# A change to a kernel

A Trainium2 kernel in raw Bass. Each change is traced through the code before it is run; then its result is given, and at the end why.

## The inputs

From the reference program:

~~~python
D_MODEL = 1024
BATCH = 1
SEQ = 512
DEPTH = 1
DEC_BATCH = 8
DEC_SEQ = 4
PAST_LEN = 2048
PAGE_SIZE = 128
A_HEADS = 8
A_HEAD_DIM = 64
A_WIDTH = A_HEADS * A_HEAD_DIM
MOBA_BLOCK = 256
MOBA_TOPK = 3
Q_BLOCK = 128
REL_BUCKETS = 32
REL_MAX_DIST = 128
G_HEADS = 4
G_KEY_DIM = D_MODEL // 2
G_VAL_DIM = D_MODEL
G_DK = G_KEY_DIM // G_HEADS
G_DV = G_VAL_DIM // G_HEADS
G_GATE_RANK = 16
G_GATE_NORMALIZER = 16.0
G_CHUNK = 32
N_GROUPS = 4
EXPERTS_PER_GROUP = 8
N_EXPERTS = N_GROUPS * EXPERTS_PER_GROUP
EXPERT_TOPK = 2
EXPERT_HIDDEN = 512
MOE_BLOCK = 128
EPS = 1e-6
IN_SIZES = (A_WIDTH, A_WIDTH, A_WIDTH, G_KEY_DIM, G_KEY_DIM, G_VAL_DIM, G_VAL_DIM, G_GATE_RANK, D_MODEL, D_MODEL)
IN_WIDTH = sum(IN_SIZES)
kernel_name = 'hybrid_moba_gla_hmoe_decode_step'
~~~

The reference program's inputs, by name, type and shape:

~~~text
x_prompt: float32 [1, 512, 1024]
x_sample: float32 [8, 4, 1024]
c_prompt: float32 [1, 1024]
c_sample: float32 [8, 1024]
cache_k: float32 [1, 160, 128, 8, 64]
cache_v: float32 [1, 160, 128, 8, 64]
state_gla: float32 [1, 8, 4, 128, 256]
page_table: int32 [8, 16]
rel_bias: float32 [32, 8]
norm1_g: float32 [1, 1024]
norm2_g: float32 [1, 1024]
w_ada: float32 [1, 1024, 6144]
b_ada: float32 [1, 6144]
w_in: float32 [1, 1024, 6672]
w_gk2: float32 [1, 16, 512]
b_gk: float32 [1, 512]
q_norm_g: float32 [1, 64]
k_norm_g: float32 [1, 64]
o_norm_g: float32 [1, 256]
w_branch_a: float32 [1, 512, 1024]
w_branch_b: float32 [1, 1024, 1024]
w_out: float32 [1, 1024, 1024]
w_router_group: float32 [1, 1024, 4]
b_router_group: float32 [1, 4]
w_router_expert: float32 [1, 1024, 32]
b_router_expert: float32 [1, 32]
w_exp_gate: float32 [1, 32, 1024, 512]
w_exp_up: float32 [1, 32, 1024, 512]
w_exp_down: float32 [1, 32, 512, 1024]
~~~

## The kernel

This version passes the check below. Parts that the changes do not touch are left out, as marked.

~~~python
from contextlib import ExitStack
import numpy as np
import concourse.bass as bass
from concourse import mybir
ALU = mybir.AluOpType
ACT = mybir.ActivationFunctionType
F32 = mybir.dt.float32
I32 = mybir.dt.int32
U32 = mybir.dt.uint32
AX = mybir.AxisListType
P = 128
D = 1024
KD = D // P
SEQ, DEC_B, DEC_T = 512, 8, 4
NS = DEC_B * DEC_T
NT = SEQ + NS
PT = SEQ // P
TILES = [(t * P, P) for t in range(PT)] + [(SEQ, NS)]
HALF = NT // 2
PAST, PAGE = 2048, 128
PAGES = PAST // PAGE
AH, AD = 8, 64
AW = AH * AD
PAIRS = AH // 2
# ... lines 25 to 29 left out
RANK = 16
# ... lines 31 to 34 left out
NG, EPG, NE = 4, 8, 32
CAP = 64
MORE = 2 * NT // CAP - 1
EB = NE + MORE
EDGES = -(-NT // CAP) - 1
EPS = 1e-6
NEG = -1e30
OFF = dict(qa=0, ka=AW, va=2 * AW, qg=3 * AW, kg=3 * AW + 512, vg=3 * AW + 1024, og=3 * AW + 2048,
           gk=3 * AW + 3072, ga=3 * AW + 3088, gb=3 * AW + 4112)
# ... lines 44 to 50 stand in the diff
    i = np.arange(P)
    c["ident"] = np.eye(P)
    c["ones"] = np.ones((P, P))
# ... lines 54 to 71 left out
    tok = i[:, None] + P * np.arange(PT + 1)[None, :]
# ... lines 73 to 82 left out
    at, cols = {}, 0
    for k, v in c.items():
        at[k] = (cols, v.shape[0], v.shape[1])
# ... lines 86 to 92 left out
def layer_kernel(nc, x_prompt, x_sample, c_prompt, c_sample, cache_k, cache_v, state_gla, page_table,
# ... lines 94 to 97 left out
    with ExitStack() as ctx:
        def sb(name, shape, dt=F32):
            return ctx.enter_context(nc.sbuf_tensor(name, shape, dt))
# ... lines 101 to 104 left out
        y_dram = nc.dram_tensor("expert_rows", [CAP * EB, D], F32, kind="Internal").ap()
        KEPT = CONST_AT["bucket_hot"][0]
        cst = sb("cst", [P, KEPT])
        def const(name):
            o, r, w = CONST_AT[name]
            return cst[0:r, o:o + w]
        ident, ones = const("ident"), const("ones")
        ring = sb("ring", [P, RING, UNIT])
        xT = sb("xT", [P, KD, NT])
        hT = sb("hT", [P, KD, NT])
# ... lines 115 to 118 left out
        wgk = sb("wgk", [P, KD, RANK])
# ... lines 120 to 123 left out
        rbfar = sb("rbfar", [P, AH])
        st = sb("stats", [P, 256])
        far_s = sb("far_s", [P, 1])
        ps = ctx.enter_context(nc.psum_tensor("ps", [P, 8, 512], F32))
        def carve(base, *sizes):
            out = []
            for n in sizes:
                out.append(work[:, base:base + n])
                base += n
            assert base <= WORK, base
            return out
        def grid(v, n):
            return v.rearrange("p (a b) -> p a b", a=n)
        o_aT = grid(work[:, 0:PAIRS * NT], PAIRS)
        o_gT = grid(work[:, 2176:2176 + KD * NT], KD)
        def wide(w, rows=P):
# ... lines 140 to 142 left out
        S = {}
        def s(name):
            if name not in S:
                S[name] = sem(name)
            return S[name]
        slot_sem = [sem(f"slot{i}_landed") for i in range(RING)]
        page_sem = [sem(f"pages{i}_landed") for i in range(RING)]
# ... lines 150 to 156 stand in the diff
            stream.append((slot_count[SLOT_ORDER[n]], pieces, used))
            return n
        def slot(n):
            return ring[:, SLOT_ORDER[n], :]
        def previous(n):
            return max((m for m in range(n) if SLOT_ORDER[m] == SLOT_ORDER[n]), default=None)
        def columns(w, lo, n, cols, at=0, k=KD):
# ... lines 164 to 172 left out
        PAGED = {}
        for what in ("k", "v"):
# ... lines 175 to 177 left out
        GLA = []
        for h in range(GH):
            a = block((s("v_ps"), 3 * h + 3), (w_in[0], OFF["qg"] + GDK * h, GDK, 0, KD), (w_in[0], OFF["kg"] + GDK * h, GDK, KD * GDK, KD),
                      (w_in[0], OFF["vg"] + GDV * h, GDV, 2 * KD * GDK, KD))
            b = block((s("og_ps"), 3 * h + 3), (w_in[0], OFF["og"] + GDV * h, GDV, 0, KD))
            GLA.append((a, b))
        MERGE = [block((s("pb_ps"), t + 1), (w_in[0], OFF["ga"] + P * t, P, 0, KD), (w_in[0], OFF["gb"] + P * t, P, KD * P, KD),
# ... lines 185 to 190 stand in the diff
            pe.wait_ge(slot_sem[SLOT_ORDER[n]], stream[n][0])
            if isinstance(stream[n][1], tuple):
                paged = [m for m in PAGED.values() if SLOT_ORDER[m] == SLOT_ORDER[n] and m <= n]
                pe.wait_ge(page_sem[SLOT_ORDER[n]], 16 * PAGES // 4 * len(paged))
# ... lines 195 to 202 left out
        def done(name):
            return next(once_sem[e] for e in ONCE if name in ONCE[e]), 1
        def after(name):
# ... lines 206 to 212 stand in the diff
            def __call__(self, eng, ins):
                ins.then_inc(self.sem, 1)
                self.n += 1
                eng.wait_ge(self.sem, self.n)
        dve_chain, act_chain = Chain("dve_own"), Chain("act_own")
        bias_stage, x_tok, sq, var, rstd, rbw, crow, vrow, hot = carve(
# ... lines 219 to 251 stand in the diff
        v_g, og, kend, state, att = grid(v_g, 5), grid(og, 5), grid(kend, 5), grid(state, 2), grid(att, 2)
        state_s, on_ = grid(state_s, DEC_B), grid(on_, 2)
        states = [state[:, 0, :], state[:, 1, :], e_end[:, 0:GDV], e_end[:, GDV:2 * GDV]]
        kend_m = grid(la, DEC_B)[0:NS]
# ... lines 256 to 262 left out
        wr, lg, one1, one2, both = carve(13600, KD * (NG + NE), 5 * (NG + NE), 5 * NE, 5 * NE, 5 * NE)
# ... lines 264 to 266 left out
        one1, one2, both = grid(one1, 5), grid(one2, 5), grid(both, 5)
# ... lines 268 to 273 left out
        yb = [xflat[:, D * (i + 1):D * (i + 2)] for i in range(3)] + carve(12288, D, D)
        xs = [hflat[0:CAP, D * i:D * i + D] for i in range(2)] + [h2_tok[0:CAP, i, :] for i in range(2)]
        xsT = [hflat[:, 2 * D + 512 * i:2 * D + 512 * i + 512] for i in range(2)]
# ... lines 277 to 283 stand in the diff
        dest_i = sb("dest_i", [P, 2, 5], I32)
        row_i = sb("row_i", [P, 2, 5], I32)
# ... lines 286 to 293 stand in the diff
        def bc(v, shape):
            return v.broadcast_to(shape)
        def further_blocks(eng, body):
            eng.wait_ge(*after("more_ready"))
            count = eng.value_load(more_i[0:1, MORE:MORE + 1], min_val=0, max_val=MORE)
# ... lines 299 to 303 left out
        sample = slice(SEQ, NT)
        own_lower8, own_lower4 = const("lower_index"), const("lower_index4")
        blk = ctx.enter_context(nc.Block())
        def load_pages(eng, n, pieces, which, sems):
            what, i = pieces
            cache = cache_k if what == "k" else cache_v
            for q in which:
                pg = 8 * i + q
                at = (4 * (pg // (4 * PAGES)) + pg % 4) * PAGES + pg // 4 % PAGES
                page = eng.value_load(ptab[0:1, at:at + 1], min_val=0, max_val=cache.shape[1] - 1)
                src = cache[0, bass.DynSlice(page, 1)].rearrange("a t h d -> (a t) (h d)")
                eng.dma_start(slot(n)[:, AW * q:AW * q + AW], src).then_inc(sems[SLOT_ORDER[n]], 16)
        @blk.sync
        def _(sp):
            sp.dma_start(x_tok[0:NS, PT, :], x_sample.rearrange("b t d -> (b t) d")).then_inc(s("x_in"), 16)
            sp.dma_start(x_tok[:, 0:PT, :], x_prompt[0].rearrange("(i p) d -> p i d", p=P)).then_inc(s("x_in"), 16)
# ... lines 320 to 325 stand in the diff
                else:
                    for dst, src in pieces:
                        sp.dma_start(dst, src).then_inc(slot_sem[SLOT_ORDER[n]], 16)
            def expert_blocks(e, par, before, expert=None):
                which = bass.DynSlice(e if expert is None else expert, 1)
                for m, w in enumerate((w_exp_gate, w_exp_up)):
                    at = 3 * par + m
                    sp.wait_ge(*(stream[BEFORE_EXPERTS[at]][2] if before is None else (s("gate_up"), before + 1)))
                    src = w[0, which].rearrange("a (p k) c -> p (a k c)", k=KD)
                    sp.dma_start(slot(at), src).then_inc(slot_sem[at], 16)
                at = 3 * par + 2
                sp.wait_ge(*(stream[BEFORE_EXPERTS[at]][2] if before is None else (s("down"), before + 1)))
                src = w_exp_down[0, which].rearrange("a (h q j) c -> q (a h) (j c)", h=2, j=2)
                sp.dma_start(grid(slot(at), 2), src).then_inc(slot_sem[at], 16)
            def rows_stored(e, r):
                sp.wait_ge(s("ye_ready"), e + 1)
                rows = y_dram.rearrange("(r b) (h c) -> h b r c", b=EB, h=2)
                for h in range(2):
                    dst = rows[h][bass.DynSlice(e, 1)].rearrange("a r c -> (a r) c")
                    sp.dma_start(dst, ye[r][CAP * h:CAP * h + CAP, :]).then_inc(s(f"ye_out{r}"), 16)
# ... lines 346 to 362 left out
        def _(pool):
            minus_half = const("minus_half")
            def rows(v, n):
# ... lines 366 to 378 left out
            for j in range(4):
                src = bass.AP(tensor=bias_dram.tensor, offset=P - 1, ap=[[P * TAB, AH], [TAB - 1, DEC_T], [1, PAGE + DEC_T]])
                pool.dma_start(near_s[32 * j:32 * j + 32, :], src).then_inc(s("near_s_in"), 16)
                src = bass.AP(tensor=bias_dram.tensor, offset=0, ap=[[P * TAB, AH], [TAB, DEC_T], [1, 1]])
                pool.dma_start(far_s[32 * j:32 * j + 32, :], src, allow_slow_non_contiguous=True).then_inc(s("near_s_in"), 16)
# ... lines 384 to 386 left out
            pool.dma_start(near, src).then_inc(s("near_in"), 16)
            for m in range(NORMED + 1):
# ... lines 389 to 395 left out
                if y >= SPQ:
                    pool.wait_ge(s("qk_tok"), m)
                    i = y - SPQ - 1
# ... lines 399 to 416 stand in the diff
                else:
                    pool.wait_ge(s("oa_taken"), 2)
# ... lines 419 to 423 left out
                for i, (_, T) in enumerate(TILES):
# ... lines 425 to 427 left out
                    pool.tensor_tensor(st[0:T, c + 1:c + 2], st[0:T, c:c + 1], minus_half[0:T, 0:1], ALU.pow).then_inc(s("o_rstd"), 1)
# ... lines 429 to 431 left out
                pool.wait_ge(s("state_s_new"), DEC_B * (h + 1))
# ... lines 433 to 475 left out
        def _(act):
# ... lines 477 to 502 left out
            act.activation(rstd, var, ACT.Sqrt).then_inc(*done("rstd_ready"))
            act.wait_ge(s("mod_set"), 1)
# ... lines 505 to 508 left out
            for n in range(QKV_TILES):
                act.wait_ge(s("pj"), n + 1)
                if n < NORMED:
# ... lines 512 to 514 left out
                    act.activation(tok_sq[T, :], ps[T, n % 4, :], ACT.Square).then_inc(s("qk_sq"), 1)
                    if n == SPQ:
# ... lines 517 to 522 stand in the diff
                    c = 32 + 4 * (x % 2)
                    act.wait_ge(s("sc_max"), x + 1)
                    act.activation(sc_p[:, x % 3, 0:n], sc_p[:, x % 3, 0:n], ACT.Exp, bias=st[:, c:c + 1],
                                   accum_out=st[:, c + 1:c + 2]).then_inc(s("sc_exp"), 1)
                if x >= 2:
                    y = x - 2
                    act.wait_ge(s("p_tr"), y + 1)
# ... lines 530 to 567 stand in the diff
            act.activation(halves(gkT[0:RANK, :]), wide(2, RANK), ACT.Copy).then_inc(*done("gk_ready"))
            for h in range(GH):
# ... lines 570 to 583 left out
                act.activation(e_end, e_end, ACT.Exp).then_inc(s("e_end"), 1)
                for i, (_, T) in enumerate(TILES):
                    act.wait_ge(s("v_ps"), 3 * h + i // 2 + 1)
                    act.activation(v_g[0:T, i, :], ps[0:T, i // 2, GDV * (i % 2):GDV * (i % 2) + GDV], ACT.Copy).then_inc(s("vg_ready"), 1)
# ... lines 588 to 593 left out
                def squares(i):
# ... lines 595 to 599 left out
                    act.activation(junk[0:T, :], ps[0:T, i % 2, 0:GDV], ACT.Square,
                                   accum_out=st[0:T, 60:61]).then_inc(s("o_sq"), 1)
# ... lines 602 to 679 left out
        def _(dve):
# ... lines 681 to 695 left out
            def mod_set(lo, hi, a):
                flat_mod = mod[:, :, :, :].rearrange("p a k c -> p (a k) c")
                link(dve.tensor_tensor(flat_mod[:, lo:hi, :], grid(ps[:, 4, 9 * lo:9 * hi], hi - lo),
                                       bc(vT[:, lo:hi].unsqueeze(2), [P, hi - lo, DEC_B + 1]), ALU.add))
                dve.scalar_tensor_tensor(gain[:, a, :, :], mod[:, 3 * a + 1, :, :], 1.0,
                                         bc(vT[:, 48 + 8 * a:56 + 8 * a].unsqueeze(2), [P, KD, DEC_B + 1]), ALU.add, ALU.mult)\
                   .then_inc(s("mod_set"), 1)
                dve.wait_ge(s("mod_set"), a + 1)
# ... lines 704 to 741 left out
            for m in range(NORMED + 1):
# ... lines 743 to 748 left out
                if m:
# ... lines 750 to 754 left out
                        dve.tensor_copy(kT[:, :, sample], v[:, :, NS:2 * NS]).then_inc(s("qk_T"), 1)
                    else:
                        i = y if y < SPQ else y - SPQ - 1
                        dst = qT if y < SPQ else kT
                        dve.tensor_copy(dst[:, :, P * i:P * i + P], grid(ps[:, 6 + y % 2, :], PAIRS)).then_inc(s("qk_T"), 1)
                if ada_after(m) is not None:
                    mod_taken(ada_after(m))
                if m < NORMED:
# ... lines 763 to 767 left out
                    dve.tensor_tensor(v(T), grid(ps[T, m % 4, :], AH), bc(st[T, c + 8:c + 16].unsqueeze(2), [n, AH, AD]),
                                      ALU.mult).then_inc(s("pj_free"), 1)
                    dve.wait_ge(s("pj_free"), m + 1)
                    if m == SPQ:
                        dve.tensor_tensor(v(s_q), v(s_q), bc(qkg[s_q, 0, :].unsqueeze(1), [NS, AH, AD]), ALU.mult)
                        dve.tensor_tensor(v(s_k), v(s_k), bc(qkg[s_k, 1, :].unsqueeze(1), [NS, AH, AD]), ALU.mult).then_inc(s("qk_tok"), 1)
                    else:
# ... lines 775 to 817 stand in the diff
                    rows = slice(64 * odd, 64 * odd + 64)
# ... lines 819 to 828 stand in the diff
                link(dve.tensor_reduce(gate, grid(logit[:, 0:PAST], NBLK), AX.X, ALU.add))
                c0, c1 = grid(cmp8[:, 0, 0:64], 8), grid(cmp8[:, 1, 0:64], 8)
                gi, gj = bc(gate.unsqueeze(1), [P, 8, 8]), bc(gate.unsqueeze(2), [P, 8, 8])
                link(dve.tensor_tensor(c0, gi, gj, ALU.is_equal))
                link(dve.tensor_tensor(c0, c0, grid(own_lower8, 8), ALU.mult))
                link(dve.tensor_tensor(c1, gi, gj, ALU.is_gt))
                link(dve.tensor_tensor(c0, c0, c1, ALU.add))
                link(dve.tensor_reduce(comb, c0, AX.X, ALU.add))
                link(dve.tensor_scalar(comb, comb, float(TOPK), NEG, ALU.is_ge, ALU.mult))
                near_part = logit[:, PAST - PAGE:PAST]
                link(dve.scalar_tensor_tensor(near_part, near_part, comb[:, 7:8], near_s[:, 0:PAGE], ALU.add, ALU.add))
                link(dve.tensor_scalar(comb, comb, far_s[:, 0:1], None, ALU.add))
                v = grid(logit[:, 0:PAST - BLK], NBLK - 1)
                dve.tensor_tensor(v, v, bc(comb[:, 0:7].unsqueeze(2), [P, NBLK - 1, BLK]), ALU.add)
# ... lines 843 to 860 stand in the diff
            dve.memset(gkT, 1.0).then_inc(*done("gk_ones"))
            link(dve.memset(q_mask, 0.0))
# ... lines 863 to 1080 left out
            pg, den = st5(144), st5(128)
# ... lines 1082 to 1112 left out
        def _(pe):
            def mm(out, lhsT, rhs, start, stop, **k):
                return pe.matmul(out, lhsT, rhs, start=start, stop=stop, **k)
            def product(w, lhs, rhs, K, rows=P):
                for half in range(2):
                    for k in range(K):
                        last = mm(ps[0:rows, 2 * w + half, 0:HALF], lhs(k), rhs(k)[:, HALF * half:HALF * half + HALF], k == 0, k == K - 1)
                return last
            def turn(out, v):
                n = v.shape[0]
                return pe.transpose(out, v, ident[0:n, 0:n])
            def mod_turned(i):
                pe.wait_ge(s("mod_rows"), i + 1)
                for j in range(4):
                    at = 9 * (4 * i + j)
# ... lines 1128 to 1187 left out
            for n in range(QKV_TILES):
# ... lines 1189 to 1210 left out
                if 1 <= n <= NORMED:
                    y = n - 1
                    pe.wait_ge(s("qk_tok"), y + 1)
                    if y >= 2:
                        pe.wait_ge(s("qk_T"), y - 1)
# ... lines 1216 to 1218 left out
                    else:
                        for a in range(PAIRS):
                            last = turn(ps[:, 6 + y % 2, P * a:P * a + P], tok[:, y % 2, P * a:P * a + P])
                    last.then_inc(s("qk_tr"), 1)
                if n >= 2 and ada_after(n - 1) is not None:
# ... lines 1224 to 1231 stand in the diff
                    rows = slice(64 * (h % 2), 64 * (h % 2) + 64)
# ... lines 1233 to 1239 stand in the diff
                    if y >= 2:
                        pe.wait_ge(s("p_T"), y - 1)
                    for j in range(y % 4 + 1):
                        last = turn(ps[:, 2 + y % 2, P * j:P * j + P], sc_p[:, y % 3, P * j:P * j + P])
                    last.then_inc(s("p_tr"), 1)
                if x >= 3:
                    y = x - 3
                    h, i = y // 4, y % 4
                    pe.wait_ge(s("p_T"), y + 1)
                    if y >= 2:
# ... lines 1250 to 1327 stand in the diff
                if h:
                    pe.wait_ge(s("og_T"), 5 * h)
                for i, (t0, T) in enumerate(TILES):
                    out = ps[0:T, i // 4, P * (i % 4):P * (i % 4) + P]
                    last = mm(out, gkT[:, t0:t0 + T], gk2[:, P * h:P * h + P], True, True)
# ... lines 1333 to 1337 left out
                if h:
                    pe.wait_ge(s("state_s_new"), DEC_B * h)
                product(2, lambda k: wq[:, k, :], lambda k: hT[:, k, :], KD)
                product(3, lambda k: wk[:, k, :], lambda k: hT[:, k, :], KD).then_inc(s("qk_ps"), 1)
# ... lines 1342 to 1344 left out
                mm(ps[:, 3, 0:NS], la[0:NS, 4 * P:5 * P], const("seq_causal"), True, True).then_inc(s("cum_ps"), 1)
# ... lines 1346 to 1377 left out
                for i in range(PT):
# ... lines 1379 to 1390 left out
                    for c in range(CPT):
# ... lines 1392 to 1396 left out
                        last = mm(ps[r, i % 2, 0:GDV], e_cum[:, t0 + CHUNK * c:t0 + CHUNK * c + CHUNK], states[n % 4], False, c == CPT - 1,
                                  skip_group_check=True)
# ... lines 1399 to 1495 left out
            def rows_turned(it, r, par):
                pe.wait_ge(s(f"xs_in{r}"), it * 16 + 16)
                rows = xs[r].rearrange("r (p k) -> r k p", k=KD)
# ... lines 1499 to 1563 left out
~~~

## The check

Each version is built for the chip and then run in the instruction-level simulator with its race detector on. The run must end, and the outputs must be finite and agree with the reference within bounds. A version can fail by a data race, a semaphore race, a deadlock, NaN or inf, wrong values, a read of memory that it has not written, or a refusal by the build. The simulator fills memory that was never written with NaN and refuses most reads of bytes that still belong to an earlier tile.

## Change 1, to the kernel above

~~~diff
--- before.py
+++ after.py
@@ -44,7 +44,7 @@
 RING = 6
 UNIT = KD * 512
 TAB = 384
-WORK = 16550
+WORK = 16580
 RBM = 255
 def shape_constants():
     c = {}
@@ -150,7 +150,8 @@
         w_used = sem("w_used")
         slot_count = [0] * RING
         stream = []
-        SLOT_ORDER = [0, 1, 2, 3, 4, 5, 0] + [1, 2, 3, 1, 2, 3, 1, 2] + [3, 4, 1, 2, 5, 0] * 9
+        SLOT_ORDER = [0, 1, 2, 3, 4, 5, 0] + [1, 2, 3, 1, 2, 3, 1, 2] + [3, 4, 1, 2, 0] * 6 + [3, 4] + [1, 2, 0, 5, 3, 4] * 3
+        SPARE = 5
         def add_block(pieces, dmas, used):
             n = len(stream)
             slot_count[SLOT_ORDER[n]] += 16 * dmas
@@ -185,6 +186,7 @@
                        (w_branch_b[0], P * t, P, 2 * KD * P, KD), (w_branch_a[0], P * t, P, 3 * KD * P, AW // P))
                  for t in range(KD)]
         OUT = [block((s("out_ps"), 4 * i + 4), (w_out[0], 512 * i, 512, 0, KD)) for i in range(2)]
+        AFTER_SPARE = min(n for n in range(GLA[0][0], len(stream)) if SLOT_ORDER[n] == SPARE)
         BEFORE_EXPERTS = [max(n for n in range(len(stream)) if SLOT_ORDER[n] == q) for q in range(RING)]
         EXP_COUNT = [slot_count[i] for i in range(RING)]
         def landed(pe, n):
@@ -206,7 +208,7 @@
             return next((once_sem[e], ONCE[e].index(name) + 1) for e in ONCE if name in ONCE[e])
         KEY_PAGES = DEC_B * PAGES
         QUADS = KEY_PAGES // 4
-        EXP_AT, WEIGHTS_AT = 22, 24
+        EXP_AT = 22
         class Chain:
             def __init__(self, name):
                 self.sem, self.n = sem(name), 0
@@ -219,33 +221,34 @@
             0, AH * TAB, 5 * D, 2 * NT, NT, NT, AH * P, 2 * D, P, TAB)
         mod_rows, cT = carve(15232, 512, KD * 32)
         crow, vrow, hot = grid(crow[0:DEC_B + 1], 2), vrow[0:64, :], hot[0:BUCKETS + 1, :]
-        near_s, own_s, ptab = carve(16000, PAGE + DEC_T, 2 * NS, DEC_B * PAGES)
-        own_s, ptab = grid(own_s, 2), ptab[0:1, :].bitcast(I32)
+        cmp8 = sb("cmp8", [P, 2, 5 * NE])
+        near_s, = carve(16448, PAGE + DEC_T)
+        own_s, ptab = grid(cmp8[:, 0, 64:64 + 2 * NS], 2), st[0:1, 128:128 + DEC_B * PAGES].bitcast(I32)
         x_tok = grid(x_tok, 5)
         cT = grid(cT, KD)
         sq = grid(sq, 2)
         bias_stage = grid(bias_stage, AH)
         rbw = rbw[0:BUCKETS + 1, :]
-        qT, kT, v_tok, near, sc_p, pt_p, tok, tok_sq = carve(
-            2176, PAIRS * NT, PAIRS * NT, 5 * AW, AH * 2 * P, 3 * 512, 2 * 512, 2 * AW, AW)
+        qT, kT, v_tok, near, logit0, logit1, q_row, pr_own = carve(
+            2176, PAIRS * NT, PAIRS * NT, 5 * AW, AH * 2 * P, PAST + NS, PAST + NS, PAIRS * DEC_B * 32, P)
         qT, kT, v_tok = grid(qT, PAIRS), grid(kT, PAIRS), grid(v_tok, 5)
-        near, sc_p, pt_p, tok = grid(near, AH), grid(sc_p, 3), grid(pt_p, 2), grid(tok, 2)
-        after_v = 2176 + 2 * PAIRS * NT + 5 * AW
+        near, pt_p = grid(near, AH), grid(q_row, 2)
+        tok, tok_sq = carve(13696, 2 * AW, AW)
+        tok = grid(tok, 2)
+        logits, o_rows = [logit0, logit1], [logit0[:, 0:AW], logit1[:, 0:AW]]
+        q_row = q_row.rearrange("p (a b c) -> p a b c", a=PAIRS, b=DEC_B)
+        kpage = grid(ring[:, SPARE, :], 8)
+        sc_p, prT = grid(ring[:, SPARE, 0:3 * 512], 3), grid(ring[:, SPARE, 2048:], PAGES)
         SPQ = PT
         s_q, s_k, s_qk = slice(64, 96), slice(96, 128), slice(64, 128)
         NORMED = 2 * PT + 1
         QKV_TILES = NORMED + PT
         def normed_rows(m):
             return s_qk if m == SPQ else slice(0, P)
+        VALUES_AT = {**{2 * v: v for v in range(1, 8)}, **{2 * v + 3: v for v in range(8, 16)}}
+        TURN_AT, SELECT_AT = 16, 18
         def ada_after(n):
             return FIRST_ADA - 1 + n if 1 <= n <= 12 - FIRST_ADA else None
-        kpage, = carve(2176, 8 * AW)
-        q_row, = carve(2176 + 2 * PAIRS * NT, PAIRS * DEC_B * 32)
-        prT, logit0, logit1 = carve(after_v, (PAGES + 1) * P, PAST + NS, PAST + NS)
-        o_rows = grid(kpage[:, 0:2 * AW], 2)
-        prT, logits, kpage = grid(prT, PAGES + 1), [logit0, logit1], grid(kpage, 8)
-        q_row = q_row.rearrange("p (a b c) -> p a b c", a=PAIRS, b=DEC_B)
-        cmp8 = sb("cmp8", [P, 2, 5 * NE])
         junk = cmp8[:, :, :].rearrange("p a b -> p (a b)")[:, 64:64 + GDV]
         (e_cum, e_neg, e_end, v_g, og, la, kend, state, att, state_s, q_mask, on_, gkT) = carve(
             2176 + KD * NT, NT, NT, NT, 5 * GDV, 5 * GDV, 8 * P, 5 * P, 2 * GDV, 2 * P, DEC_B * GDV, 288, 2 * GDV, NT)
@@ -277,7 +280,7 @@
         hid = [hflat[:, 3 * D + 256 * i:3 * D + 256 * i + 256] for i in range(2)]
         hidT = [hflat[:, 3 * D + 512 + 256 * i:3 * D + 512 + 256 * i + 256] for i in range(2)]
         ye = [xflat[:, 512 * i:512 * i + 512] for i in range(4)]
-        blk_cmp, zero_rows = carve(14600, NE * MORE, D)
+        blk_cmp, zero_rows, cnt, base = carve(14600, NE * MORE, D, NE, NE)
         zero_rows = zero_rows[0:CAP, :]
         wts = sb("wts", [P, 2, 5])
         dest = sb("dest", [P, 2, 5])
@@ -286,8 +289,6 @@
         blk_i = sb("blk_i", [P, 2, 5], I32)
         place = sb("place", [P, 2, 2, 5])
         rbias = sb("rbias", [NG + NE, 1])
-        cnt = sb("cnt", [P, NE])
-        base = sb("base", [P, NE])
         more_i = sb("more_i", [1, MORE + 1], I32)
         idx = sb("idx", [CAP, EB], I32)
         idx_cur = sb("idx_cur", [CAP, 1], I32)
@@ -320,6 +321,9 @@
             for n, (_, pieces, _) in enumerate(stream):
                 if previous(n) is not None:
                     sp.wait_ge(*stream[previous(n)][2])
+                if n == AFTER_SPARE:
+                    sp.wait_ge(s("p_tr"), 32)
+                    sp.wait_ge(s("pv_s"), 2 * PAGES // 2)
                 if isinstance(pieces, tuple):
                     sp.wait_ge(s("page_table_in"), 16)
                     load_pages(sp, n, pieces, range(0, 8, 2), slot_sem)
@@ -399,18 +403,23 @@
                     dst, T = ((k_prompt[0, 0, P * i:P * i + P], slice(0, P)) if y > SPQ
                               else (k_sample[0].rearrange("b t h d -> (b t) h d"), s_k))
                     pool.dma_start(dst.rearrange("t h d -> t (h d)"), tok[T, y % 2, :]).then_inc(s(f"k_out{y % 2}"), 16)
+            def half_pages(what, i):
+                n = PAGED[(what, i)]
+                pool.wait_ge(*stream[previous(n)][2])
+                load_pages(pool, n, (what, i), range(1, 8, 2), page_sem)
+            pool.wait_ge(s("page_table_in"), 16)
+            for i in range(4):
+                half_pages("k", i)
             pool.wait_ge(s("v_ready"), 5)
             pool.dma_start(v_prompt[0, 0].rearrange("(i p) h d -> p i (h d)", p=P), v_tok[:, 0:PT, :]).then_inc(s("v_out"), 16)
             pool.dma_start(v_sample[0].rearrange("b t h d -> (b t) (h d)"), v_tok[0:NS, PT, :]).then_inc(s("v_out"), 16)
+            for i in range(4, KEY_PAGES // 8):
+                half_pages("k", i)
+            for i in range(KEY_PAGES // 8):
+                half_pages("v", i)
             pool.wait_ge(s("k_out0"), 16 * 3)
             pool.wait_ge(s("k_out1"), 16 * 2)
             pool.wait_ge(s("v_out"), 32)
-            pool.wait_ge(s("page_table_in"), 16)
-            for what in ("k", "v"):
-                for i in range(KEY_PAGES // 8):
-                    n = PAGED[(what, i)]
-                    pool.wait_ge(*stream[previous(n)][2])
-                    load_pages(pool, n, (what, i), range(1, 8, 2), page_sem)
             for h in range(GH):
                 if h:
                     pool.wait_ge(s("state_s_out"), 16 * h)
@@ -517,6 +526,31 @@
                         act.activation(v_tok[0:NS, PT, :], ps[0:NS, n % 4, :], ACT.Copy).then_inc(s("v_ready"), 1)
                 else:
                     act.activation(v_tok[:, n - NORMED, :], ps[:, n % 4, :], ACT.Copy).then_inc(s("v_ready"), 1)
+            def exponent(g):
+                act.wait_ge(s("l_max"), g + 1)
+                act.activation(logits[g], logits[g], ACT.Exp, bias=st[:, 48:49], accum_out=st[:, 49:50]).then_inc(s("l_exp"), 1)
+            def weights(g, part):
+                if g:
+                    act.wait_ge(s("pv_s"), PAGES // 2)
+                for q in part:
+                    act.wait_ge(s("pr_tr"), 5 * g + q + 1)
+                    if q < 4:
+                        act.activation(prT[:, 4 * q:4 * q + 4, :], grid(ps[:, (6, 1)[q % 2], :], 4), ACT.Copy).then_inc(s("pr_T"), 1)
+                    else:
+                        act.activation(pr_own[0:NS, :], ps[0:NS, 7, 384:512], ACT.Copy).then_inc(s("pr_T"), 1)
+            def sample_heads(g):
+                act.wait_ge(s("o_sel"), g + 1)
+                act.activation(o_aT[:, :, SEQ + 16 * g:SEQ + 16 * g + 16], grid(ps[:, 7, 256 + 64 * g:320 + 64 * g], PAIRS), ACT.Copy)\
+                   .then_inc(s("oa_taken"), 1)
+            for pg in range(KEY_PAGES):
+                act.wait_ge(s("page_tr"), pg + 1)
+                if pg >= 8:
+                    act.wait_ge(s("page_sc"), pg // 4 - 1)
+                act.activation(kpage[:, pg % 8, :], ps[:, pg % 3, :], ACT.Copy).then_inc(s("page_T"), 1)
+                if pg == 4 * EXP_AT + 3:
+                    exponent(0)
+            weights(0, range(5))
+            exponent(1)
             for x in range(34):
                 if x < 32:
                     n = P * (x % 4 + 1)
@@ -530,38 +564,13 @@
                     if y >= 2:
                         act.wait_ge(s("p_pv"), y - 1)
                     act.activation(pt_p[:, y % 2, 0:P * (y % 4 + 1)], ps[:, 2 + y % 2, 0:P * (y % 4 + 1)], ACT.Copy).then_inc(s("p_T"), 1)
-            def exponent(g):
-                act.wait_ge(s("l_max"), g + 1)
-                act.activation(logits[g], logits[g], ACT.Exp, bias=st[:, 48:49], accum_out=st[:, 49:50]).then_inc(s("l_exp"), 1)
-            def weights(g):
-                if g:
-                    act.wait_ge(s("pv_s"), KEY_PAGES // 16)
-                for q in range(5):
-                    act.wait_ge(s("pr_tr"), 5 * g + q + 1)
-                    if q < 4:
-                        act.activation(prT[:, 4 * q:4 * q + 4, :], grid(ps[:, 6 + q % 2, :], 4), ACT.Copy).then_inc(s("pr_T"), 1)
-                    else:
-                        act.activation(prT[0:NS, PAGES, :], ps[0:NS, 3, 384:512], ACT.Copy).then_inc(s("pr_T"), 1)
-            act.wait_ge(s("p_ov"), 32)
-            act.wait_ge(s("p_pv"), 32)
-            act.wait_ge(s("k_out0"), 16 * 3)
-            act.wait_ge(s("k_out1"), 16 * 2)
-            act.wait_ge(*after("own_ps"))
-            for pg in range(KEY_PAGES):
-                act.wait_ge(s("page_tr"), pg + 1)
-                if pg >= 8:
-                    act.wait_ge(s("page_sc"), pg // 4 - 1)
-                act.activation(kpage[:, pg % 8, :], ps[:, pg % 3, :], ACT.Copy).then_inc(s("page_T"), 1)
-                if pg == 4 * EXP_AT + 3:
-                    exponent(0)
-                if pg == 4 * WEIGHTS_AT + 3:
-                    weights(0)
-            exponent(1)
-            weights(1)
-            for g in range(2):
-                act.wait_ge(s("o_sel"), g + 1)
-                act.activation(o_aT[:, :, SEQ + 16 * g:SEQ + 16 * g + 16], grid(ps[:, 2, 64 * g:64 * g + 64], PAIRS), ACT.Copy)\
-                   .then_inc(s("oa_taken"), 1)
+                if x == TURN_AT:
+                    weights(1, range(0, 2))
+                if x == TURN_AT + 1:
+                    weights(1, range(2, 5))
+                if x == SELECT_AT + 1:
+                    sample_heads(0)
+            sample_heads(1)
             act.wait_ge(*after("gk_ps"))
             act.wait_ge(*after("gk_ones"))
             act.wait_ge(s("v_out"), 32)
@@ -775,43 +784,6 @@
                         dve.tensor_tensor(v(T), v(T), bc(qkg[T, 0 if m < SPQ else 1, :].unsqueeze(1), [P, AH, AD]), ALU.mult)\
                            .then_inc(s("qk_tok"), 1)
             dve.wait_ge(s("mod_tr"), len(ADA))
-            mod_set(16, 48, 1)
-            dve.wait_ge(s("near_s_in"), 16 * 8)
-            for g in range(2):
-                for j in range(4):
-                    q = slice(32 * j, 32 * j + 32)
-                    b = DEC_T * (4 * g + j)
-                    dve.tensor_copy(own_s[q, g, b:b + DEC_T], near_s[q, PAGE:PAGE + DEC_T])
-            dve.wait_ge(s("near_in"), 16)
-            for x in range(32 + 4):
-                if x < 32:
-                    h, i = x // 4, x % 4
-                    c = 32 + 4 * (x % 2)
-                    n = P * (i + 1)
-                    far = P * max(i - 1, 0)
-                    dve.wait_ge(s("sc_ps"), x + 1)
-                    if x >= 3:
-                        dve.wait_ge(s("p_tr"), x - 2)
-                    if far:
-                        dve.tensor_scalar(sc_p[:, x % 3, 0:far], ps[:, x % 2, 0:far], rbfar[:, h:h + 1], None, ALU.add)
-                    link(dve.tensor_tensor(sc_p[:, x % 3, far:n], ps[:, x % 2, far:n], near[:, h, 2 * P - (n - far):2 * P], ALU.add))
-                    dve.tensor_reduce(st[:, c:c + 1], sc_p[:, x % 3, 0:n], AX.X, ALU.max, negate=True).then_inc(s("sc_max"), 1)
-                if 1 <= x <= 32:
-                    y = x - 1
-                    c = 32 + 4 * (y % 2)
-                    n = P * (y % 4 + 1)
-                    dve.wait_ge(s("sc_exp"), y + 1)
-                    link(dve.reciprocal(st[:, c + 2:c + 3], st[:, c + 1:c + 2]))
-                    dve.tensor_scalar(sc_p[:, y % 3, 0:n], sc_p[:, y % 3, 0:n], st[:, c + 2:c + 3], None, ALU.mult).then_inc(s("p_norm"), 1)
-                if x >= 4:
-                    y = x - 4
-                    h, i = y // 4, y % 4
-                    rows = slice(64 * (h % 2), 64 * (h % 2) + 64)
-                    dve.wait_ge(s("p_pv"), y + 1)
-                    dve.tensor_copy(o_aT[rows, h // 2, P * i:P * i + P], ps[rows, 4 + y % 2, 0:P]).then_inc(s("p_ov"), 1)
-            dve.wait_ge(s("k_out0"), 16 * 3)
-            dve.wait_ge(s("k_out1"), 16 * 2)
-            dve.wait_ge(s("v_out"), 32)
             link(dve.memset(q_row.rearrange("p a b c -> p (a b c)"), 0.0))
             for a in range(PAIRS):
                 for odd in range(2):
@@ -819,10 +791,20 @@
                     c = 8 * a + 4 * odd
                     last = dve.tensor_copy(q_row[rows, a, :, c:c + DEC_T], qT[rows, a, sample].rearrange("p (b t) -> p b t", t=DEC_T))
             last.then_inc(*done("q_row"))
+            mod_set(16, 48, 1)
+            dve.wait_ge(s("near_s_in"), 16 * 8)
+            for g in range(2):
+                for j in range(4):
+                    q = slice(32 * j, 32 * j + 32)
+                    b = DEC_T * (4 * g + j)
+                    last = dve.tensor_copy(own_s[q, g, b:b + DEC_T], near_s[q, PAGE:PAGE + DEC_T])
+            link(last)
+            dve.wait_ge(s("k_out0"), 16 * 3)
+            dve.wait_ge(s("k_out1"), 16 * 2)
             dve.wait_ge(*after("own_ps"))
             for g in range(2):
                 dve.tensor_tensor(logits[g][:, PAST:], ps[:, 3, NS * g:NS * g + NS], own_s[:, g, :], ALU.add)
-            def softmax(g):
+            def softmax_max(g):
                 logit = logits[g]
                 dve.wait_ge(s("sc_taken"), 4 * g + 4)
                 gate, comb = st[:, 80:88], st[:, 88:96]
@@ -843,18 +825,53 @@
                 v = logit[:, PAST - BLK:PAST - PAGE]
                 link(dve.tensor_scalar(v, v, comb[:, 7:8], None, ALU.add))
                 dve.tensor_reduce(st[:, 48:49], logit, AX.X, ALU.max, negate=True).then_inc(s("l_max"), 1)
+            def softmax_norm(g):
                 dve.wait_ge(s("l_exp"), g + 1)
                 link(dve.reciprocal(st[:, 50:51], st[:, 49:50]))
-                dve.tensor_scalar(logit, logit, st[:, 50:51], None, ALU.mult).then_inc(s("l_norm"), 1)
+                dve.tensor_scalar(logits[g], logits[g], st[:, 50:51], None, ALU.mult).then_inc(s("l_norm"), 1)
             for n in range(QUADS // 4):
                 dve.wait_ge(s("page_sc"), 4 * n + 4)
                 dve.tensor_copy(logits[n // 4][:, 512 * (n % 4):512 * (n % 4) + 512], ps[:, 4 + n % 2, :]).then_inc(s("sc_taken"), 1)
+                if n == 5:
+                    softmax_norm(0)
                 if n % 4 == 3:
-                    softmax(n // 4)
-            for g in range(2):
-                dve.wait_ge(s("pv_s"), KEY_PAGES // 16 * (g + 1))
-                dve.tensor_tensor(o_rows[:, g, :].rearrange("p (h d) -> p h d", h=AH), grid(ps[:, g, :], AH),
+                    softmax_max(n // 4)
+            def sample_rows(g):
+                dve.wait_ge(s("pv_s"), PAGES // 2 * (g + 1))
+                dve.tensor_tensor(o_rows[g].rearrange("p (h d) -> p h d", h=AH), grid(ps[:, g, :], AH),
                                   bc(const("row_head").unsqueeze(2), [P, AH, AD]), ALU.mult).then_inc(s("o_rows"), 1)
+            dve.wait_ge(s("near_in"), 16)
+            for x in range(32 + 4):
+                if x < 32:
+                    h, i = x // 4, x % 4
+                    c = 32 + 4 * (x % 2)
+                    n = P * (i + 1)
+                    far = P * max(i - 1, 0)
+                    dve.wait_ge(s("sc_ps"), x + 1)
+                    if x >= 3:
+                        dve.wait_ge(s("p_tr"), x - 2)
+                    if far:
+                        dve.tensor_scalar(sc_p[:, x % 3, 0:far], ps[:, 4 + x % 2, 0:far], rbfar[:, h:h + 1], None, ALU.add)
+                    link(dve.tensor_tensor(sc_p[:, x % 3, far:n], ps[:, 4 + x % 2, far:n], near[:, h, 2 * P - (n - far):2 * P], ALU.add))
+                    dve.tensor_reduce(st[:, c:c + 1], sc_p[:, x % 3, 0:n], AX.X, ALU.max, negate=True).then_inc(s("sc_max"), 1)
+                if x == 1:
+                    softmax_norm(1)
+                if 1 <= x <= 32:
+                    y = x - 1
+                    c = 32 + 4 * (y % 2)
+                    n = P * (y % 4 + 1)
+                    dve.wait_ge(s("sc_exp"), y + 1)
+                    link(dve.reciprocal(st[:, c + 2:c + 3], st[:, c + 1:c + 2]))
+                    dve.tensor_scalar(sc_p[:, y % 3, 0:n], sc_p[:, y % 3, 0:n], st[:, c + 2:c + 3], None, ALU.mult).then_inc(s("p_norm"), 1)
+                if x >= 4:
+                    y = x - 4
+                    h, i = y // 4, y % 4
+                    rows = slice(64 * (h % 2), 64 * (h % 2) + 64)
+                    dve.wait_ge(s("p_pv"), y + 1)
+                    dve.tensor_copy(o_aT[rows, h // 2, P * i:P * i + P], ps[rows, 7, P * (y % 2):P * (y % 2) + P]).then_inc(s("p_ov"), 1)
+                if x == SELECT_AT - 1:
+                    sample_rows(0)
+            sample_rows(1)
             dve.wait_ge(s("oa_taken"), 2)
             dve.wait_ge(s("v_out"), 32)
             dve.memset(att.rearrange("p a b -> p (a b)"), 0.0).then_inc(*done("att_set"))
@@ -1224,8 +1241,75 @@
                     mod_turned(ada_after(n - 1))
                 if ada_after(n) is not None:
                     ada(ada_after(n))
-            pe.wait_ge(s("qk_T"), NORMED)
+            def own_scores():
+                pe.wait_ge(s("qk_T"), NORMED)
+                pe.wait_ge(*after("q_row"))
+                for b in range(DEC_B):
+                    r = slice(32 * (b % 4), 32 * (b % 4) + 32)
+                    for a in range(PAIRS):
+                        last = mm(ps[r, 3, NS * (b // 4):NS * (b // 4) + NS], q_row[:, a, b, :], kT[:, a, sample], a == 0, a == PAIRS - 1,
+                                  skip_group_check=True)
+                last.then_inc(*done("own_ps"))
+            pe.wait_ge(s("pj_free"), NORMED)
             pe.wait_ge(s("v_ready"), 5)
+            for quad in range(QUADS + 1):
+                if quad < QUADS:
+                    for pg in range(4 * quad, 4 * quad + 4):
+                        n = PAGED[("k", pg // 8)]
+                        landed(pe, n)
+                        if pg >= 3:
+                            pe.wait_ge(s("page_T"), pg - 2)
+                        for a in range(PAIRS):
+                            last = turn(ps[:, pg % 3, P * a:P * a + P], slot(n)[:, AW * (pg % 8) + P * a:AW * (pg % 8) + P * a + P])
+                        last.then_inc(s("page_tr"), 1)
+                if quad == 0:
+                    own_scores()
+                if quad:
+                    y = quad - 1
+                    g, page = y // PAGES, y % PAGES
+                    pe.wait_ge(s("page_T"), 4 * y + 4)
+                    if page % 4 == 0 and y >= 8:
+                        pe.wait_ge(s("sc_taken"), y // 4 - 1)
+                    for a in range(PAIRS):
+                        for j in range(4):
+                            last = mm(ps[32 * j:32 * j + 32, 4 + y // 4 % 2, P * (page % 4):P * (page % 4) + P], q_row[:, a, 4 * g + j, :],
+                                      kpage[:, (4 * y + j) % 8, P * a:P * a + P], a == 0, a == PAIRS - 1, skip_group_check=True)
+                    last.then_inc(s("page_sc"), 1)
+            def weights_turned(g, part):
+                pe.wait_ge(s("l_norm"), g + 1)
+                for q in part:
+                    if q == 4:
+                        last = turn(ps[0:NS, 7, 384:512], logits[g][:, PAST:])
+                    else:
+                        if q >= 2:
+                            pe.wait_ge(s("pr_T"), 5 * g + q - 1)
+                        for page in range(4 * q, 4 * q + 4):
+                            last = turn(ps[:, (6, 1)[q % 2], P * (page % 4):P * (page % 4) + P], logits[g][:, P * page:P * page + P])
+                    last.then_inc(s("pr_tr"), 1)
+            def page_values(v):
+                g, i = v // (PAGES // 2), v % (PAGES // 2)
+                if i == 0:
+                    pe.wait_ge(s("pr_T"), 5 * g + 5)
+                    for j in range(4):
+                        mm(ps[32 * j:32 * j + 32, g, :], pr_own[0:NS, 32 * j:32 * j + 32], v_tok[0:NS, PT, :], True, False,
+                           skip_group_check=True)
+                n = PAGED[("v", v)]
+                landed(pe, n)
+                for page in (2 * i, 2 * i + 1):
+                    for j in range(4):
+                        q = 4 * (page % 2) + j
+                        last = mm(ps[32 * j:32 * j + 32, g, :], prT[:, page, 32 * j:32 * j + 32], slot(n)[:, AW * q:AW * q + AW],
+                                  False, page == PAGES - 1, skip_group_check=True)
+                last.then_inc(s("pv_s"), 1)
+            def selected(g):
+                pe.wait_ge(s("o_rows"), g + 1)
+                for a in range(PAIRS):
+                    at = 256 + 64 * g + 16 * a
+                    last = mm(ps[:, 7, at:at + 16], o_rows[g][:, P * a:P * a + P], const("row_token"), True, True)
+                last.then_inc(s("o_sel"), 1)
+            weights_turned(0, range(5))
+            page_values(0)
+            pe.wait_ge(s("sc_taken"), QUADS // 4)
             for x in range(32 + 3):
                 if x < 32:
                     h, i = x // 4, x % 4
@@ -1233,7 +1317,15 @@
                     n = P * (i + 1)
                     if x >= 2:
                         pe.wait_ge(s("sc_max"), x - 1)
-                    mm(ps[:, x % 2, 0:n], qT[rows, h // 2, P * i:P * i + P], kT[rows, h // 2, 0:n], True, True).then_inc(s("sc_ps"), 1)
+                    mm(ps[:, 4 + x % 2, 0:n], qT[rows, h // 2, P * i:P * i + P], kT[rows, h // 2, 0:n], True, True).then_inc(s("sc_ps"), 1)
+                if x in VALUES_AT:
+                    page_values(VALUES_AT[x])
+                if x == TURN_AT:
+                    weights_turned(1, range(0, 2))
+                if x == TURN_AT + 1:
+                    weights_turned(1, range(2, 5))
+                if x == SELECT_AT:
+                    selected(0)
                 if 2 <= x <= 33:
                     y = x - 2
                     pe.wait_ge(s("p_norm"), y + 1)
@@ -1250,78 +1342,13 @@
                         pe.wait_ge(s("p_ov"), y - 1)
                     rows = slice(64 * (h % 2), 64 * (h % 2) + 64)
                     for j in range(i + 1):
-                        last = mm(ps[rows, 4 + y % 2, 0:P], v_tok[:, j, AD * h:AD * h + AD], pt_p[:, y % 2, P * j:P * j + P], j == 0, j == i)
+                        last = mm(ps[rows, 7, P * (y % 2):P * (y % 2) + P], v_tok[:, j, AD * h:AD * h + AD], pt_p[:, y % 2, P * j:P * j + P],
+                                  j == 0, j == i, skip_group_check=True)
                     last.then_inc(s("p_pv"), 1)
-            pe.wait_ge(*after("q_row"))
-            pe.wait_ge(s("p_ov"), 32)
-            for b in range(DEC_B):
-                r = slice(32 * (b % 4), 32 * (b % 4) + 32)
-                for a in range(PAIRS):
-                    last = mm(ps[r, 3, NS * (b // 4):NS * (b // 4) + NS], q_row[:, a, b, :], kT[:, a, sample], a == 0, a == PAIRS - 1,
-                              skip_group_check=True)
-            last.then_inc(*done("own_ps"))
-            def weights_turned(g):
-                pe.wait_ge(s("l_norm"), g + 1)
-                for q in range(4):
-                    if q >= 2:
-                        pe.wait_ge(s("pr_T"), 5 * g + q - 1)
-                    for page in range(4 * q, 4 * q + 4):
-                        last = turn(ps[:, 6 + q % 2, P * (page % 4):P * (page % 4) + P], logits[g][:, P * page:P * page + P])
-                    last.then_inc(s("pr_tr"), 1)
-                turn(ps[0:NS, 3, 384:512], logits[g][:, PAST:]).then_inc(s("pr_tr"), 1)
-            def attend(g):
-                pe.wait_ge(s("pr_T"), 5 * g + 5)
-                for j in range(4):
-                    mm(ps[32 * j:32 * j + 32, g, :], prT[0:NS, PAGES, 32 * j:32 * j + 32], v_tok[0:NS, PT, :], True, False,
-                       skip_group_check=True)
-                for i in range(PAGES // 2):
-                    if g == 0 and i == 2:
-                        pe.wait_ge(s("sc_taken"), QUADS // 4)
-                        product(2, lambda k: wgk[:, k, :], lambda k: hT[:, k, :], KD, RANK).then_inc(*done("gk_ps"))
-                    n = PAGED[("v", PAGES // 2 * g + i)]
-                    landed(pe, n)
-                    for page in (2 * i, 2 * i + 1):
-                        for j in range(4):
-                            q = 4 * (page % 2) + j
-                            last = mm(ps[32 * j:32 * j + 32, g, :], prT[:, page, 32 * j:32 * j + 32], slot(n)[:, AW * q:AW * q + AW],
-                                      False, page == PAGES - 1, skip_group_check=True)
-                    last.then_inc(s("pv_s"), 1)
-            def selected(g):
-                pe.wait_ge(s("o_rows"), g + 1)
-                if g:
-                    pe.wait_ge(s("oa_taken"), g)
-                for a in range(PAIRS):
-                    last = mm(ps[:, 2, 64 * g + 16 * a:64 * g + 16 * a + 16], o_rows[:, g, P * a:P * a + P], const("row_token"), True, True)
-                last.then_inc(s("o_sel"), 1)
-            for quad in range(QUADS + 1):
-                if quad < QUADS:
-                    for pg in range(4 * quad, 4 * quad + 4):
-                        n = PAGED[("k", pg // 8)]
-                        landed(pe, n)
-                        if pg >= 3:
-                            pe.wait_ge(s("page_T"), pg - 2)
-                        for a in range(PAIRS):
-                            last = turn(ps[:, pg % 3, P * a:P * a + P], slot(n)[:, AW * (pg % 8) + P * a:AW * (pg % 8) + P * a + P])
-                        last.then_inc(s("page_tr"), 1)
-                if quad:
-                    y = quad - 1
-                    g, page = y // PAGES, y % PAGES
-                    pe.wait_ge(s("page_T"), 4 * y + 4)
-                    if page % 4 == 0 and y >= 8:
-                        pe.wait_ge(s("sc_taken"), y // 4 - 1)
-                    for a in range(PAIRS):
-                        for j in range(4):
-                            last = mm(ps[32 * j:32 * j + 32, 4 + y // 4 % 2, P * (page % 4):P * (page % 4) + P], q_row[:, a, 4 * g + j, :],
-                                      kpage[:, (4 * y + j) % 8, P * a:P * a + P], a == 0, a == PAIRS - 1, skip_group_check=True)
-                    last.then_inc(s("page_sc"), 1)
-                if quad == WEIGHTS_AT:
-                    weights_turned(0)
-            attend(0)
-            weights_turned(1)
-            selected(0)
-            attend(1)
+            product(2, lambda k: wgk[:, k, :], lambda k: hT[:, k, :], KD, RANK).then_inc(*done("gk_ps"))
             selected(1)
             pe.wait_ge(s("oa_taken"), 2)
+            pe.wait_ge(s("p_ov"), 32)
             pe.wait_ge(*after("gk_ready"))
             for h in range(GH):
                 a_blk, b_blk = GLA[h]
~~~

### Trace

1. Hunks in order.
- `WORK` 16550 to 16580.
- `SLOT_ORDER` rewritten; `SPARE = 5` taken from the paged stretch.
- `AFTER_SPARE` added; `WEIGHTS_AT` dropped.
- Carves: logits, `q_row`, `pr_own`, `near_s` move in `work`; `own_s` goes to `cmp8`, `ptab` to `st`, `kpage`/`sc_p`/`prT` to ring slot 5, `pt_p` onto `q_row`.
- `cnt`, `base` move into `work`.
- SP: two waits at `AFTER_SPARE`. Pool: page loads reordered.
- ACT: page copies, `exponent`, `weights(0)` precede the prompt loop; `weights(1)` and `sample_heads` go inside or after it.
- DVE: `q_row` now precedes `mod_set(16, 48, 1)`; softmax split; prompt loop last, banks 4/5 and 7.
- PE: page scores first, `own_scores` after quad 0, prompt loop with page values woven in.

2. Space. From 2176: qT to 4352, kT 6528, v_tok 9088, near 11136, logit0 13216, logit1 15296, q_row 16320, pr_own 16448, near_s 16580. That equals `WORK`. The 14600 carve: 512 + 1024 + 32 + 32 ends at 16200. `work` grows 30 words per partition while `cnt` and `base` free 64, so the total falls.

3. Slots. Prefix 7 + 8 = 15, then 30 + 2 = 32 for the paged blocks, then 18 for GLA, MERGE and OUT (8 + 8 + 2). No paged block uses slot 5. GLA starts at 47, so `AFTER_SPARE` = 50, and SP waits there for `p_tr` 32 and `pv_s` 16. Neither needs a later block, since the last value block is 46. No cycle here.

4. Does `kpage` in slot 5 overwrite a weight still being read? ACT's first write waits `page_tr` 1, which PE increments after its projection reads of that slot, and matmuls complete in order. `prT` over the upper half: `weights(0)` waits `pr_tr` 1, issued behind every `page_sc` matmul. `sc_p`: DVE writes after `sc_ps` 1. All three are ordered.

5. Does logit1 (13216 to 15296) hit `tok` (13696) or `mod_rows` (15232)? DVE waits `k_out0` 48, `k_out1` 32 and `own_ps` before writing logits; PE's `own_ps` follows `qk_T` NORMED. `q_row` covers `mod_rows` from 15296 and `cT`; its memset follows `mod_tr` len(ADA), incremented after PE turned the last rows. `pt_p` over `q_row`: ACT's first write follows `p_tr` 1, behind the last score matmul. Closed.

6. Softmax order. At n = 3 `softmax_max(0)` gives `l_max` 1. ACT's `exponent(0)` at pg 91 needs page turns, page scores through `page_sc` 21, and that `l_max` 1. DVE n = 5 waits `page_sc` 24, then `l_exp` 1, and PE reaches quad 24 on what DVE gave through n = 3. `softmax_max(1)` rewrites st[48] at n = 7, after `l_exp` 1. `softmax_norm(1)` at x = 1 waits `l_exp` 2, and ACT runs `exponent(1)` before x = 0. PE's `weights_turned(1)` comes at x = 16, by which time values 1 to 7 (x = 2 to 14) have given `pv_s` 8, which ACT wants. No deadlock appears.

7. PSUM. Entering the page loop PE writes banks 0 to 2 after `pj_free` NORMED and `v_ready` 5, so the projection banks are free. Bank 3 for `own_scores` is covered by the same waits. In the prompt loop banks 4/5 follow `sc_taken` 8.

8. Who else holds bank 4 or 5 at the first page scores? `mod_set` reads `grid(ps[:, 4, 9 * lo:9 * hi], hi - lo)`. With lo = 16, hi = 48 that is bank 4, columns 144 to 431, all partitions. The new DVE order is: `last.then_inc(*done("q_row"))`, and only then `mod_set(16, 48, 1)`. Previously `mod_set` stood first, so PE's `q_row` wait also covered the read.

9. Following PE: quad 0 turns pages 0 to 3, then `own_scores` waits `qk_T` NORMED and `after("q_row")`, writing bank 3. Quad 1 turns pages 4 to 7, waits `page_T` 4 and takes y = 0. The guard `if page % 4 == 0 and y >= 8` is false, so PE writes `ps[32 * j:32 * j + 32, 4 + y // 4 % 2, ...]` = bank 4, columns 0 to 127, and at y = 1 columns 128 to 255, overlapping columns 144 to 255.

10. Does some other edge put the `mod_set` read before that write? `page_T` comes from ACT, whose page loop waits `page_tr` and `page_sc` only up to pg 91; its earlier `mod_set` wait is for 1, and this call gives the second increment. `landed` depends on SP and Pool DMAs, which for the first pages wait on PE use and the page table. `own_ps` runs PE to DVE, the wrong direction. The first DVE-to-PE signal after the read is `sc_taken`, which PE asks for only at y = 8. `q_row` is incremented before the read issues. Nothing printed orders the two.

11. The effect: the Trainium skill's PSUM page says a TensorE write and a VectorE read of the same bank and quadrant at once collide even at different columns, and the hardware does not arbitrate. Here the columns overlap too from y = 1. In time the read probably finishes during the turning of pages 4 to 7, so values might survive, but a race detector asks for an ordering, and none exists.

12. Remaining places. Bank 7: prompt outputs use columns 0 to 255, selected heads 256 to 383, the own turn 384 to 511; `skip_group_check` is set on the prompt outputs and each group is written out by PE in sequence. Bank 6 and bank 1 for weights follow `page_T` and `pr_T`. Initialization of the off-diagonal part of `own_s` lies in omitted lines.

13. Forecast: the slot map, carves and softmax chain hold. The moved `q_row` signal no longer covers DVE's read of bank 4, and PE's first page scores write it unordered. A data race on PSUM bank 4 is expected first; the doubt is whether an unseen wait closes it.

Verdict before the run: it fails with a data race (chance of passing: 17 in 100).

### Result

The version failed with a data race.

~~~text
PsumBankConflict: PSUM bank conflict (core 0): PE WRITE(ps) and the earlier DVE READ(ps) both use PSUM bank 4, partitions 0-31, and nothing orders them: the earlier instruction is DVE instruction #110 and engine PE is only synchronized with DVE instructions through #109.
Prior Instruction I-5793 : DVE TensorTensor out=[dt.float32@mod_set+144:[[432, 128], [1, 288]]] in=[dt.float32@ps_set+2192:[[4096, 128], [1, 288]], dt.float32@vT_set+16:[[64, 128], [1, 32], [0, 9]]] op=AluOpType.add  update:S[dve_own]++1
Current Instruction I-7810 :  PE Matmult wait:S[page_T]>=4 out=[dt.float32@ps_set+2048:[[4096, 32], [1, 128]]] in=[dt.float32@ring_set+20480:[[24576, 128], [1, 128]], dt.float32@work_set+15296:[[16580, 128], [1, 32]]] start_tensor_calc=True stop_tensor_calc=False tile_size=(128, 32) tile_position=(0, 0) 
~~~

## Trying a fix

Steps 8 to 10 found it: I-5793 is the bank 4 read in `mod_set(16, 48, 1)`, #110; `q_row` covers #109 only; I-7810 is the first page-score write. `mod_set` goes first again. The same slip stands in bank 7: outputs against `p_ov` reads, `selected` against ACT.

~~~diff
--- before.py
+++ after.py
@@ -541,5 +541,5 @@
             def sample_heads(g):
                 act.wait_ge(s("o_sel"), g + 1)
-                act.activation(o_aT[:, :, SEQ + 16 * g:SEQ + 16 * g + 16], grid(ps[:, 7, 256 + 64 * g:320 + 64 * g], PAIRS), ACT.Copy)\
+                act.activation(o_aT[:, :, SEQ + 16 * g:SEQ + 16 * g + 16], grid(ps[:, 6, 256 + 64 * g:320 + 64 * g], PAIRS), ACT.Copy)\
                    .then_inc(s("oa_taken"), 1)
             for pg in range(KEY_PAGES):
@@ -785,4 +785,5 @@
                            .then_inc(s("qk_tok"), 1)
             dve.wait_ge(s("mod_tr"), len(ADA))
+            mod_set(16, 48, 1)
             link(dve.memset(q_row.rearrange("p a b c -> p (a b c)"), 0.0))
             for a in range(PAIRS):
@@ -792,5 +793,4 @@
                     last = dve.tensor_copy(q_row[rows, a, :, c:c + DEC_T], qT[rows, a, sample].rearrange("p (b t) -> p b t", t=DEC_T))
             last.then_inc(*done("q_row"))
-            mod_set(16, 48, 1)
             dve.wait_ge(s("near_s_in"), 16 * 8)
             for g in range(2):
@@ -1304,7 +1304,10 @@
             def selected(g):
                 pe.wait_ge(s("o_rows"), g + 1)
+                pe.wait_ge(s("pr_T"), 10)
+                if g:
+                    pe.wait_ge(s("oa_taken"), g)
                 for a in range(PAIRS):
                     at = 256 + 64 * g + 16 * a
-                    last = mm(ps[:, 7, at:at + 16], o_rows[g][:, P * a:P * a + P], const("row_token"), True, True)
+                    last = mm(ps[:, 6, at:at + 16], o_rows[g][:, P * a:P * a + P], const("row_token"), True, True)
                 last.then_inc(s("o_sel"), 1)
             weights_turned(0, range(5))
@@ -1339,6 +1342,6 @@
                     h, i = y // 4, y % 4
                     pe.wait_ge(s("p_T"), y + 1)
-                    if y >= 2:
-                        pe.wait_ge(s("p_ov"), y - 1)
+                    if y:
+                        pe.wait_ge(s("p_ov"), y)
                     rows = slice(64 * (h % 2), 64 * (h % 2) + 64)
                     for j in range(i + 1):
~~~

`q_row` now follows the bank 4 read. `p_ov` at y needs DVE's x = y + 3, whose scores PE has issued. `selected` moves to bank 6, free at `pr_T` 10, which ACT reaches after x = 17; `oa_taken` guards its reuse. The own turn at x = 17 uses partitions 0-31, while unfinished reads use 64-127. No space is added. The risk is another hidden conflict in left-out lines or a miscounted wait. Chance of passing: 72 in 100.

The patched version passed the check.

The run confirms that the patched version passes the check; it was not run on a chip. Moving `mod_set(16, 48, 1)` cures the bank 4 race and gives up one part of the change, the `q_row` signal ahead of it. The bank 7 hunks are not proven, since no run tested them alone. `p_ov` at y ends the overlap of PE's output y with DVE's copy of output y - 1. It is stricter than bank and quadrant ask where y is a multiple of 4 above 0, since the head changes there and output y - 1 lies in the other 64 partitions. For g = 1 neither added wait in `selected` adds an ordering: `page_values(8)` has waited for `pr_T` 10, and `p_T` 32, which PE has waited for, comes after ACT's `sample_heads(0)`. So `oa_taken` is not what guards the reuse of bank 6.

## Why change 1 failed

The deciding rule, from the message and the Trainium skill's PSUM page, is that bank and quadrant count, not addresses. In the passing kernel `mod_set` stood ahead of the `q_row` signal, so PE's wait covered the read for the page scores; the prompt outputs that wrote the bank before them stood behind `p_norm`, also given after the read. The page says simultaneous access raises an error and returns wrong data on a chip, so the hazard is real.

The trace in hindsight. The forecast was right. Steps 8 to 10 decided it, and the message settles the doubt about an unseen wait.

Step 12 is false in passing bank 7 because "prompt outputs use columns 0 to 255", with other columns for the rest. In the failing version `pe.wait_ge(s("p_ov"), y - 1)` covers outputs through y - 2 only, so DVE may still copy output y - 1 from the same partitions, for example y = 1 against y = 0, rows 0 to 63. `selected(0)` likewise writes bank 7 at x = 18 with no wait for ACT's copy of the own turn, nor for DVE's copy of output 14 from partitions 64 to 127. By the bank rule these are further likely conflicts. The patched version orders the first and moves `selected` to bank 6, but no run showed either.

Step 4's claim about projection reads and slot 5 rests on left-out lines; step 12 leaves part of `own_s` to them.

To carry over. When a signal is moved ahead of other work on its engine, list the accesses it used to cover, in PSUM or SBUF, and for each conflicting access that comes after the wait find another edge that orders the two. In PSUM, disjoint columns in one bank and quadrant separate nothing between two engines.
